# A change to a kernel

A Trainium2 kernel in Tile. Each change is traced through the code before it is run; then its result is given, and at the end why.

## The inputs

From the reference program:

~~~python
D_MODEL = 2048
BATCH = 1
SEQ = 256
DEPTH = 2
PLE_DIM = 256
MIX_WIDTH = D_MODEL
DN_WIDTH = MIX_WIDTH // 2
HG_WIDTH = MIX_WIDTH - DN_WIDTH
DN_HEAD_DIM = 128
DN_HEADS = DN_WIDTH // DN_HEAD_DIM
HG_HEAD_DIM = 128
HG_HEADS = HG_WIDTH // HG_HEAD_DIM
CONV_WIDTH = 4
DN_CHUNK = 64
HG_CHUNK = 64
NORM_EPS = 1e-6
L2_EPS = 1e-6
SPLITS = (3 * DN_WIDTH, DN_WIDTH, DN_HEADS, DN_HEADS, HG_WIDTH, HG_WIDTH, HG_WIDTH, HG_WIDTH)
IN_WIDTH = sum(SPLITS)
kernel_name = "hybrid_gdn_hgrn2_parallel_heads"
_drawn_inputs = setup_inputs
def setup_inputs(seed: int = 0) -> dict:
    key = jax.random.key(seed)
    ks = jax.random.split(key, 16)
    f32 = jnp.float32
    x = jax.random.normal(ks[0], (BATCH, SEQ, D_MODEL), f32)
    p = jax.random.normal(ks[1], (DEPTH, BATCH, SEQ, PLE_DIM), f32)
    norm_w = 1.0 + 0.02 * jax.random.normal(ks[2], (DEPTH, D_MODEL), f32)
    w_in = jax.random.normal(ks[3], (DEPTH, D_MODEL, IN_WIDTH), f32) * D_MODEL ** -0.5
    dn_conv_w = jax.random.normal(ks[4], (DEPTH, CONV_WIDTH, 3 * DN_WIDTH), f32) * CONV_WIDTH ** -0.5
    dn_A_log = jnp.log(jax.random.uniform(ks[5], (DEPTH, DN_HEADS), f32, 1.0, 16.0))
    dt = jnp.exp(jax.random.uniform(ks[6], (DEPTH, DN_HEADS), f32, np.log(1e-3), np.log(1e-1)))
    dn_dt_bias = dt + jnp.log(-jnp.expm1(-dt))
    dn_norm_w = 1.0 + 0.02 * jax.random.normal(ks[7], (DEPTH, DN_HEAD_DIM), f32)
    hg_lb_logits = 0.5 * jax.random.normal(ks[8], (DEPTH, HG_WIDTH), f32)
    hg_norm_w = 1.0 + 0.02 * jax.random.normal(ks[9], (DEPTH, HG_HEAD_DIM), f32)
    w_out = jax.random.normal(ks[10], (DEPTH, MIX_WIDTH, D_MODEL), f32) * MIX_WIDTH ** -0.5
    w_ple_up = jax.random.normal(ks[11], (DEPTH, PLE_DIM, D_MODEL), f32) * PLE_DIM ** -0.5
    w_ple_gate = jax.random.normal(ks[12], (DEPTH, D_MODEL, D_MODEL), f32) * D_MODEL ** -0.5
    final_norm_w = 1.0 + 0.02 * jax.random.normal(ks[13], (D_MODEL,), f32)
    return {"x": x, "p": p, "norm_w": norm_w, "w_in": w_in, "dn_conv_w": dn_conv_w,
            "dn_A_log": dn_A_log, "dn_dt_bias": dn_dt_bias, "dn_norm_w": dn_norm_w,
            "hg_lb_logits": hg_lb_logits, "hg_norm_w": hg_norm_w, "w_out": w_out,
            "w_ple_up": w_ple_up, "w_ple_gate": w_ple_gate, "final_norm_w": final_norm_w}
def setup_inputs(seed=0):
    import zlib
    import numpy as np
    out = dict(_drawn_inputs(seed))
    spreads = {}
    factors = {'norm_w': 2.826,
     'dn_norm_w': 6.296,
     'hg_lb_logits': 3.452,
     'hg_norm_w': 6.043,
     'final_norm_w': 2.774}
    for name, (base, spread) in spreads.items():
        noise = np.random.default_rng([zlib.crc32(name.encode()), seed]).standard_normal(out[name].shape)
        drawn = base * np.exp(spread * noise) if base else spread * noise
        out[name] = __import__('jax').numpy.asarray(drawn.astype(out[name].dtype))
    for name, factor in factors.items():
        out[name] = (out[name] * factor).astype(out[name].dtype)
    return out
~~~

## The kernel

This version passes the check below. Parts that the changes do not touch are left out, as marked.

~~~python
from contextlib import ExitStack
import numpy as np
import concourse.bass as bass
import concourse.tile as tile
from concourse import mybir
from concourse._compat import with_exitstack
F32 = mybir.dt.float32
F32R = mybir.dt.float32r
I32 = mybir.dt.int32
AF = mybir.ActivationFunctionType
ALU = mybir.AluOpType
PSUM = bass.MemoryType.PSUM
DEPTH, D, T, KT = 2, 2048, 256, 16
NG = 4
PIECES = ((0, 1), (1, 2), (2, 4))
NWARM = 8
RUNS = slice(0, 256), slice(256, 512)
BIG = float(2.0 ** 60)
EPS = 1e-6
START = {"dq": 0, "dk": 1024, "dv": 2048, "dz": 3072, "ba": 4096, "hq": 4112, "hf": 5136, "hi": 6160, "hz": 7184}
def chunk_cols(chunk):
    return [(START[k], 16) if k == "ba" else (START[k] + 256 * g, 256) for k, g in chunk]
DELAY = {
# ... lines 24 to 27 left out
DELAY_AT = {
# ... lines 29 to 38 left out
def delay(kind, g, step):
    return DELAY_AT.get(f"{kind}{g}{step}", DELAY[kind][step])
def in_order():
    kq = lambda g: (("dk", g), ("dq", g))
    vz = lambda g: (("dv", g), ("dz", g))
    fq = lambda g: (("hf", g), ("hq", g))
    iz = lambda g: (("hi", g), ("hz", g))
    return [(("dz", 0), ("ba", 0)), kq(0), (("dv", 0),), fq(0), kq(1), vz(1), iz(0), fq(1), kq(2), vz(2), iz(1),
            kq(3), vz(3), fq(2), iz(2), fq(3), iz(3)]
OUT_KTS = (0, 1, 2, 3, 4, 5, 8, 9, 10, 11, 6, 7, 12, 13, 14, 15)
def stage_plan(what, l):
    chunks = in_order() if what == "in" else [(("out", c),) for c in range(4)] if what == "out" else \
        [(("gate", c),) for c in range(4)]
    kts = OUT_KTS if what == "out" else tuple(range(KT))
    order = [(c, kts[q:q + 4]) for q in range(0, KT, 4) for c in (0, 1)]
    order += [(c, kts[q:q + 4]) for c in range(2, len(chunks)) for q in range(0, KT, 4)]
    return chunks, order
def make_plan():
    steps, off = [], 0
    def add(what, l, c, cols, k, first, last):
        nonlocal off
        n = sum(w for _, w in cols)
        steps.append(dict(what=what, l=l, c=c, cols=cols, n=n, kts=k, off=off, first=first, last=last))
        off += 128 * n * len(k)
# ... lines 63 to 90 left out
PAR = {}
def _lay_params():
    off = 0
    for name, n in (("nw", DEPTH * KT), ("dnw", DEPTH), ("hnw", DEPTH), ("cw", DEPTH * 24 * 4),
                    ("alog", DEPTH * 16), ("dtb", DEPTH * 16), ("lbl", DEPTH * 8)):
        PAR[name] = (off, n)
        off += n
    return off
NPAR = _lay_params()
UNITS = (1, 2, 4, 8, 16, 32)
NMASK = 32 + 32 * len(UNITS)
# ... lines 102 to 118 left out
def trunk(ctx: ExitStack, tc: tile.TileContext, head, xT, x, pT, W, par, fw, cst, msk, eye, out):
    nc = tc.nc
    pool = lambda name, bufs, **kw: ctx.enter_context(tc.tile_pool(name=name, bufs=bufs, **kw))
    cp = pool("const", 1)
    hp = pool("hres", 1)
    ap_ = pool("acts", 13)
    wr = pool("wraw", 3)
    ws = pool("wsplit", 3)
    tp = pool("tmp", 6)
    mp = pool("mix", 1)
    sp = pool("small", 2)
    pd = pool("psd", 3, space=PSUM)
    pm = pool("psm", 5, space=PSUM)
    V, S, G = nc.vector, nc.scalar, nc.gpsimd
    WRAW = 3
    h = [hp.tile([128, 2, 512], F32, name=f"h{c}") for c in range(4)]
    pr = cp.tile([128, NPAR], F32, name="pr")
    cs = cp.tile([128, 832], F32, name="cs")
    ms = cp.tile([128, NMASK], I32, name="ms")
    def first(out, in_):
        tc.keep_in_program_order(nc.sync.dma_start(out=out, in_=in_))
    NNW = KT
    xt = [mp.tile([128, 1024 if k else 1024 + NNW], F32, tag="et" if k < 2 else "kq", name=f"xt{k}", bufs=2)
          for k in range(4)]
    def xk(k, n=1):
        o = (0 if k // 4 else NNW) + T * (k % 4)
        return xt[k // 4][:, o:o + T * n]
    def xT_(i, j):
        return xT[128 * T * i:128 * T * j].rearrange("(p f) -> p f", p=128)
    def x_(k):
        first(xt[k], xT_(4 * k, 4 * k + 4))
    def xtok(c):
        first(h[c], x[c])
    follow = {
        2: lambda: x_(1),
        4: lambda: x_(2),
        5: lambda: first(pr, par),
        7: lambda: x_(3),
        9: lambda: first(cs, cst),
        17: lambda: first(ms, msk),
        22: lambda: xtok(0),
        25: lambda: xtok(1),
        28: lambda: xtok(2),
        31: lambda: xtok(3),
    }
    def first_loads():
        s = steps[0]
        n = s["n"]
        raw = raws[0] = wr.tile([128, 1088], F32, tag="raw", name="raw0")
        first(xt[0][:, :NNW + T], head)
        for i, j in PIECES:
            tc.keep_in_program_order(nc.scalar.dma_start(
                out=raw[:, n * i:n * j], in_=W[128 * n * i:128 * n * j].rearrange("(p f) -> p f", p=128)))
            if i:
                first(xt[0][:, NNW + T * i:NNW + T * j], xT_(i, j))
        S.preload_act_table_set("natural_log_exp_and_others")
        V.memset(zeros.bitcast(F32), 0.0)
        warm(NWARM // 2)
        begun = warm(NWARM // 2)
        load(1, after=begun)
        load(2)
        state["loaded"] = 3
    zeros = cp.tile([128, 128], F32R, name="zeros")
    warm_ps = pm.tile([128, 512], F32, tag="m", name="warm")
    def warm(n):
        return [PE.matmul(warm_ps, zeros, zeros.unsqueeze(1).to_broadcast([128, 4, 128]), start=True, stop=True)
                for _ in range(n)][0]
    def first_prep():
        n = steps[0]["n"]
        raw = raws.pop(0)
        w = [ws.tile([128, 1088], F32R, tag=t, name=t + "0") for t in ("whi", "wlo")]
        a = [[ap_.tile([128, 2 * T], F32R, tag=t, name=f"n0{t}{kp}") for t in ("ahi", "alo")] for kp in range(2)]
        for k in range(4):
            kp, sl, x, sc = k // 2, slice(T * (k % 2), T * (k % 2) + T), xk(k), xt[0][:, k:k + 1]
            wsl = slice(n * k, n * k + n)
            S.activation(a[kp][0][:, sl], x, AF.Copy, scale=sc)
            S.activation(w[0][:, wsl], raw[:, wsl], AF.Copy)
            V.scalar_tensor_tensor(a[kp][1][:, sl], x, sc, a[kp][0][:, sl].bitcast(F32), ALU.mult, ALU.subtract)
            V.tensor_tensor(w[1][:, wsl], raw[:, wsl], w[0][:, wsl].bitcast(F32), ALU.subtract)
        ready[0] = [(w[0][:, n * k:n * k + n], w[1][:, n * k:n * k + n]) for k in range(4)]
        state["prepped"] = 1
        return [tuple(t) for t in a]
    ident, ones, SL, UI = (cs[:, 128 * j:128 * j + 128] for j in range(4))
    keep, ident64 = cs[:, 512:768], cs[:, 768:832]
    epsc = cp.tile([128, 1], F32, name="epsc")
    G.memset(epsc, EPS)
    lnhd = cp.tile([128, 1], F32, name="lnhd")
    G.memset(lnhd, float(-0.5 * np.log(128.0)))
    onec = cp.tile([128, 1], F32, name="onec")
    G.memset(onec, 1.0)
    dr = pool("scratch", 1, space=bass.MemoryType.DRAM)
    d2 = dr.tile([66048], F32, name="d2")
    dfull = lambda d: d.rearrange("(i x) -> i x", i=4)[:, 0:16384].rearrange("i (p c) -> p i c", c=128)
    ddiag = lambda d: d.rearrange("(q x) -> q x", q=32)[:, 0:2048].rearrange("q (s f) -> q s f", s=16)[:, :, 0:16]
    SLr = cp.tile([128, 128], F32R, name="SLr")
    hA = cp.tile([128, 4, 128], F32, name="hA")
    def clear_scratch():
        V.tensor_copy(SLr, SL)
        G.memset(hA[64:128, :, 0:64], 0.0)
        zero = tp.tile([128, 512], F32, tag="tmp", name="zero")
        G.memset(zero, 0.0)
        tc.keep_in_program_order(nc.scalar.dma_start(out=dfull(d2), in_=zero.rearrange("p (i c) -> p i c", i=4)))
    def P(name, i, n=1):
        o = PAR[name][0] + i
        return pr[:, o:o + n]
    def bc(ap, n):
        return ap.unsqueeze(2).to_broadcast([ap.shape[0], ap.shape[1], n])
    def bc1(ap, n):
        return ap.unsqueeze(1).to_broadcast([ap.shape[0], n, ap.shape[1]])
    negA = cp.tile([128, DEPTH * 16], F32, name="negA")
    lb = cp.tile([128, DEPTH, 8], F32, name="lb")
    oml = cp.tile([128, DEPTH, 8], F32, name="oml")
    def gate_constants():
        S.activation(negA, P("alog", 0, DEPTH * 16), AF.Exp)
        V.tensor_scalar(negA, negA, -1.0, None, ALU.mult)
        lg = [P("lbl", 8 * l, 8) for l in range(DEPTH)]
        mx = sp.tile([128, 8], F32, tag="lb0", name="mx")
        V.tensor_tensor(mx, lg[0], lg[1], ALU.max)
        ee = sp.tile([128, DEPTH, 8], F32, tag="lb1", name="ee")
        for l in range(DEPTH):
            V.tensor_tensor(ee[:, l], lg[l], mx, ALU.subtract)
        S.activation(ee, ee, AF.Exp)
        den = sp.tile([128, 8], F32, tag="lb2", name="den")
        V.tensor_tensor(den, ee[:, 0], ee[:, 1], ALU.add)
        V.reciprocal(den, den)
        for l in range(DEPTH):
            V.tensor_tensor(ee[:, l], ee[:, l], den, ALU.mult)
        V.tensor_tensor(lb[:, 0], ee[:, 0], ee[:, 0], ALU.subtract)
        V.tensor_tensor(lb[:, 1], ee[:, 0], ee[:, 1], ALU.add)
        V.tensor_tensor(lb[:, 1], lb[:, 1], ee[:, 0], ALU.subtract)
        V.tensor_scalar(oml, lb, -1.0, 1.0, ALU.mult, ALU.add)
    class PEOrder:
        def matmul(self, *a, **k):
            return tc.keep_in_program_order(nc.tensor.matmul(*a, **k))
        def transpose(self, *a, **k):
            return tc.keep_in_program_order(nc.tensor.transpose(*a, **k))
    PE = PEOrder()
    live = []
    def spawn(gen):
        live.append([gen, 0])
        advance(live[-1])
    def advance(job):
        try:
            while True:
                r = next(job[0])
                if not callable(r) or not r():
                    job[1] = r
                    return
        except StopIteration:
            live.remove(job)
    def tick():
        for job in list(live):
            if callable(job[1]):
                if job[1]():
                    advance(job)
            else:
                job[1] -= 1
                if job[1] <= 0:
                    advance(job)
    steps, _ = make_plan()
    raws, ready = {}, {}
    LOOK, LOAD = 2, 4
    state = dict(next=0, loaded=0, prepped=0)
    def load(n, after=None):
        s = steps[n]
        f = s["n"] * len(s["kts"])
        raw = raws[n] = wr.tile([128, 1088], F32, tag="raw", name=f"raw{n}")
        i = nc.sync.dma_start(out=raw[:, :f], in_=W[s["off"]:s["off"] + 128 * f].rearrange("(p f) -> p f", p=128))
        if n <= 17:
            tc.keep_in_program_order(i)
        if after is not None:
            tc.add_manual_dep(i.ins, after.ins.name, mybir.DependencyInfo(
                mybir.DependencyClass.Sync, mybir.DependencyReason.DATA), reason="later")
        if n in follow:
            follow[n]()
    def prep(n):
        s = steps[n]
        f = s["n"] * len(s["kts"])
        raw = raws.pop(n)
        if n >= len(steps) - 2:
            ready[n] = [split(raw[:, 512 * j:512 * j + 512], j, None, f"w{n}") for j in range(2)]
            return
        hi = ws.tile([128, 1088], F32R, tag="whi", name=f"whi{n}")
        lo = ws.tile([128, 1088], F32R, tag="wlo", name=f"wlo{n}")
        w = f // 4 if n < 2 else f
        parts = [slice(j, j + w) for j in range(0, f, w)]
        for sl in parts:
            S.activation(hi[:, sl], raw[:, sl], AF.Copy)
        for sl in parts:
            V.tensor_tensor(lo[:, sl], raw[:, sl], hi[:, sl].bitcast(F32), ALU.subtract)
        ready[n] = [(hi[:, j * s["n"]:(j + 1) * s["n"]], lo[:, j * s["n"]:(j + 1) * s["n"]]) for j in range(len(s["kts"]))]
    def ahead(n):
        while state["loaded"] < min(len(steps), n + 1 + LOAD) or state["prepped"] < min(len(steps), n + 1 + LOOK):
            if state["loaded"] < min(len(steps), n + 1 + LOAD, state["prepped"] + WRAW):
                load(state["loaded"])
                state["loaded"] += 1
            else:
                prep(state["prepped"])
                state["prepped"] += 1
    def products(n, m, psums, act, js=range(4), run=None, parts=range(3)):
# ... lines 319 to 326 left out
        for j, (hi, lo) in enumerate(ready[n]):
# ... lines 328 to 332 left out
            for i, (a, b) in enumerate(((ah, hi), (ah, lo), (al, hi))):
                if i not in parts:
                    continue
                PE.matmul(o, a, b[:, cols], start=(s["first"] and j == 0 and i == 0),
                          stop=(s["last"] and j == len(ready[n]) - 1 and i == 2))
    def run_step(psums, act):
# ... lines 339 to 356 left out
    def tmp(name, shape=(128, 512)):
        return tp.tile([128, 512], F32, tag="tmp", name=name)
    def sigmoid(dst, src, e=None):
        if e is None:
            S.activation(dst, src, AF.Exp, scale=-1.0)
            V.tensor_scalar(dst, dst, BIG, 1.0, ALU.min, ALU.add)
        else:
            S.activation(e, src, AF.Exp, scale=-1.0)
            V.tensor_scalar(e, e, BIG, None, ALU.min)
            V.tensor_scalar(dst, e, 1.0, None, ALU.add)
        S.activation(dst, dst, AF.Ln)
        S.activation(dst, dst, AF.Exp, scale=-1.0)
    def ev(name):
        return mp.tile([128, 512], F32, tag="ev", name=name, bufs=1)
    def small(tag, n=4):
        return sp.tile([128, n], F32, tag=tag, name=tag)
    def split(src, kp, scales, name):
        hi = ap_.tile([128, 2 * T], F32R, tag="ahi", name=f"{name}hi{kp}")
        lo = ap_.tile([128, 2 * T], F32R, tag="alo", name=f"{name}lo{kp}")
        if scales is None:
            S.activation(hi, src, AF.Copy)
            V.tensor_tensor(lo, src, hi.bitcast(F32), ALU.subtract)
            return hi, lo
        w = 2 * T // len(scales)
        for j, sc in enumerate(scales):
            S.activation(hi[:, w * j:w * j + w], src[:, w * j:w * j + w], AF.Copy, scale=sc)
        for j, sc in enumerate(scales):
            sl = slice(w * j, w * j + w)
            V.scalar_tensor_tensor(lo[:, sl], src[:, sl], sc, hi[:, sl].bitcast(F32), ALU.mult, ALU.subtract)
        return hi, lo
    def norm_scales(l, kp):
        return [P("nw", l * KT + 2 * kp + j) for j in range(2)]
    def turn(c, name, scales):
        out = []
        for half in range(2):
            ps = pm.tile([128, 512], F32, tag="m", name=f"{name}t{c}{half}")
            for j in range(2):
                for m in range(2):
                    k = 2 * half + j
                    PE.transpose(ps[:, 256 * j + 128 * m:256 * j + 128 * m + 128], h[c][:, m, 128 * k:128 * k + 128], ident)
            out.append(split(ps, 2 * c + half, scales(2 * c + half), name))
        return out
    first_ss = []
    def first_squares(kp):
        sq = mp.tile([128, 512], F32, tag="R", name=f"x2{kp}", bufs=2) if not kp else tmp(f"x2{kp}")
        S.activation(sq, xk(2 * kp, 2), AF.Square)
        if kp:
            V.tensor_tensor(first_ss[0], first_ss[0], sq, ALU.add)
        else:
            first_ss.append(sq)
    def first_rt():
        ps = pm.tile([128, 512], F32, tag="m", name="x2s")
        for m in range(2):
            for j in range(2):
                PE.matmul(ps[:, m:m + 1], first_ss[0][:, 256 * j + 128 * m:256 * j + 128 * m + 128], onec,
                          start=j == 0, stop=j == 1)
        return rms_token(ps[:, 0:2], slice(0, 2), "s0")
    def rms_token(ss, ms, name):
        small2 = lambda x: mp.tile([128, 2], F32, tag=x, name=name + x, bufs=2)[:, ms]
        r, x, t = small2("rt"), small2("rtx"), small2("rtt")
        V.tensor_scalar(x, ss, 1.0 / D, EPS, ALU.mult, ALU.add)
        return rsqrt_newton(r, x, t)
    def rsqrt_newton(r, x, t):
        S.activation(r, x, AF.Ln)
        S.activation(r, r, AF.Exp, scale=-0.5)
        V.tensor_tensor(t, r, r, ALU.mult)
        V.scalar_tensor_tensor(t, t, -0.5, x, ALU.mult, ALU.mult)
        V.scalar_tensor_tensor(r, t, 1.5, r, ALU.add, ALU.mult)
        return r
    class Stat:
        def __init__(self, name):
            self.name = name
            self.ss = mp.tile([128, 2, 4], F32, tag="ss", name=name + "ss", bufs=2)
        def add(self, c, m):
            S.activation(tmp(self.name + f"sq{c}{m}"), h[c][:, m], AF.Square,
                         accum_out=self.ss[:, m, c:c + 1])
        def cols(self):
            x = mp.tile([128, 2], F32, tag="ssum", name=self.name + "sum", bufs=2)
            V.tensor_reduce(x.unsqueeze(2), self.ss, mybir.AxisListType.X, ALU.add)
            return rms_token(x, slice(0, 2), self.name)
    def mix(tag, n, bufs, name):
        return mp.tile([128, n], F32, tag=tag, name=name, bufs=bufs)
    def v4(ap):
        return ap.rearrange("p (a b) -> p a b", b=128)
    def head_norm(o, f, sz, nw, kp, y, name, wait):
        yt = tmp(name + "yt")
        for i in range(4):
            hh, t = divmod(i, 2)
            V.scalar_tensor_tensor(v4(yt)[:, i], o[:, i], f[:, i:i + 1],
                                   sz[:, 256 * t + 128 * hh:256 * t + 128 * hh + 128], ALU.mult, ALU.mult)
        yield wait
        ps = pm.tile([128, 512], F32, tag="m", name=name + "yp")
        for i in range(4):
            PE.transpose(ps[:, 128 * i:128 * i + 128], v4(yt)[:, i], ident)
        y[kp] = split(ps, kp, [nw], name)
    def gate_z(ps, c0, rt, name):
        zs = ev(name + "zs")
        for t in range(2):
            S.activation(zs[:, 256 * t:256 * t + 256], ps[t][:, c0:c0 + 256], AF.Copy, scale=rt[:, t:t + 1])
        sz = mix("sz", 512, 3, name + "sz")
        sigmoid(sz, zs)
        G.tensor_tensor(sz, zs, sz, ALU.mult)
        return sz
    def evict(ps, c0, n, rt, name):
        et = mix("et", 1024, 2, name + "et")[:, :2 * n].rearrange("p (t n) -> p t n", t=2)
        for t in range(2):
            S.activation(et[:, t], ps[t][:, c0:c0 + n], AF.Copy, scale=rt[:, t:t + 1])
        return et
    def turned(et, c0, name):
        ps = pm.tile([128, 512], F32, tag="m", name=name)
        for i in range(4):
            hh, t = divmod(i, 2)
            PE.transpose(ps[:, 128 * i:128 * i + 128], et[:, t, c0 + 128 * hh:c0 + 128 * hh + 128], ident)
        return ps
    def rms_factor(f, ss):
        S.activation(f, ss, AF.Ln, scale=1.0 / 128, bias=epsc)
        S.activation(f, f, AF.Exp, scale=-0.5)
    class DN:
        def __init__(self, l, g, row, y):
            self.l, self.g, self.row, self.y = l, g, row, y
            self.n, self.done = f"dn{l}{g}", set()
        def after(self, x):
            return lambda: x in self.done
        def wait(self, step):
            return delay("d", self.g, step)
        def dz(self, ps, c0):
            self.sz = gate_z(ps, c0, self.row.rt, self.n)
            self.done.add("z")
            yield 1
        def decay(self):
            g, n = self.g, self.n
            self.beta = self.row.beta[:, 4 * g:4 * g + 4]
            gg = self.row.gg[:, 4 * g:4 * g + 4]
            ugs = []
            for j in range(2):
                ug = tp.tile([128, 512], F32R, tag="tmp", name=n + f"ug{j}")
                G.tensor_tensor(v4(ug), bc1(UI, 4), bc(self.row.gp[j][:, 4 * g:4 * g + 4].bitcast(F32), 128), ALU.mult)
                ugs.append(ug)
            yield self.wait("D")
            pD = pm.tile([128, 512], F32, tag="m", name=n + "pD")
            for j in range(2):
                PE.matmul(pD, SLr, ugs[j], start=j == 0, stop=j == 1)
            self.Dt = mix("Dt", 512, 1, n + "Dt")
            S.activation(self.Dt, pD, AF.Exp)
            pG = pm.tile([128, 512], F32, tag="m", name=n + "pG")
            PE.matmul(pG[:, :2], UI, gg[:, 1::2], start=True, stop=True)
            self.eG, self.neG = small("eG", 2), small("neG", 2)
            S.activation(self.eG, pG[:, :2], AF.Exp)
            V.tensor_scalar(self.neG, self.eG, -1.0, None, ALU.mult)
            self.done.add("D")
        def conv(self, ps, which):
            l, g, n = self.l, self.g, self.n + "qkv"[which]
            ac = tmp(n + "ac")
            w0 = lambda m: (l * 24 + which * 8 + 2 * g + m) * 4
            for m in range(2):
                sl = slice(256 * m, 256 * m + 256)
                S.activation(ac[:, sl], ps[:, sl], AF.Copy, scale=P("cw", w0(m) + 3))
            for m in range(2):
                for j in (2, 1, 0):
                    a = ac[:, 256 * m + 3 - j:256 * m + 256]
                    V.scalar_tensor_tensor(a, ps[:, 256 * m:256 * m + 253 + j], P("cw", w0(m) + j), a, ALU.mult, ALU.add)
            sg = tmp(n + "sg")
            sigmoid(sg, ac)
            return ac, sg
        def conv_silu_kq(self, ps, which, w):
            ac, sg = self.conv(ps, which)
            for hh in range(2):
                V.tensor_tensor(self.kq[:, hh, :, w, :], v4(ac[:, 256 * hh:256 * hh + 256]),
                                v4(sg[:, 256 * hh:256 * hh + 256]), ALU.mult)
        def stat(self, w, name):
            ps = pm.tile([128, 512], F32, tag="m", name=self.n + name)
            for i in range(4):
                PE.transpose(ps[:, 128 * i:128 * i + 128], self.kq[:, i // 2, i % 2, w, :], ident)
            ss = small(name)
            for i in range(4):
                S.activation(sp.tile([128, 128], F32, tag="junk", name="junk", bufs=1), ps[:, 128 * i:128 * i + 128],
                             AF.Square, accum_out=ss[:, i:i + 1])
            return ps, ss
        def dkdq(self, ps, c0):
            n = self.n
            et = evict(ps, c0, 512, self.row.rt, n + "kq")
            yield self.wait("c")
            pk, pq = turned(et, 0, n + "pkc"), turned(et, 256, n + "pqc")
            self.kq = mix("kq", 1024, 2, n + "kq").rearrange("p (h t w c) -> p h t w c", h=2, t=2, w=2)
            self.conv_silu_kq(pk, 1, 0)
            spawn(self.k_side())
            self.conv_silu_kq(pq, 0, 1)
            spawn(self.q_side())
        def k_side(self):
# ... lines 546 to 548 left out
            pk, ss = self.stat(0, "ssk")
            self.ktail = mix("ktail", 256, 1, n + "kt")
            V.tensor_tensor(v4(self.ktail), v4(pk)[:, 0::2], v4(self.Dt)[:, 0::2, 127:128].to_broadcast([128, 2, 128]),
                            ALU.mult)
# ... lines 553 to 562 left out
        def q_side(self):
            n, kq = self.n, self.kq
            yield self.wait("q")
            yield self.after("k")
            Bt = self.Bt = v4(mix("Bt", 512, 1, n + "Bt"))
            self.QK = v4(mix("QK", 512, 2, n + "QK"))
            Dt = v4(self.Dt)
            for hh in range(2):
                pg = pm.tile([128, 512], F32, tag="m", name=n + f"pg{hh}")
                for t in range(2):
                    PE.matmul(pg[:, 256 * t:256 * t + 256], kq[:, hh, t, 0, :],
                              kq[:, hh, t, :, :].rearrange("p w c -> p (w c)"), start=True, stop=True)
                for t in range(2):
# ... lines 576 to 580 left out
            d1 = dr.tile([66048], F32, tag="dB", name=n + "d1", bufs=2)
            nc.scalar.dma_start(out=dfull(d1), in_=Bt)
            fx = tmp(n + "fx")[0:32].rearrange("q (w a b) -> q w a b", w=2, a=16)
            F, X = fx[:, 0], fx[:, 1]
            nc.scalar.dma_start(out=X, in_=eye)
# ... lines 586 to 595 left out
            for c in range(1, 16):
                pr_ = sp.tile([32, 15, 15], F32, tag="prod", name=n + f"pr{c}", bufs=1)
                i = V.tensor_tensor(pr_[:, :c, :c], X[:, :c, :c], bc1(F[:, :c, c], c), ALU.mult)
                if c == 1:
                    tc.keep_in_program_order(i)
                V.tensor_reduce(X[:, :c, c:c + 1], pr_[:, :c, :c], mybir.AxisListType.X, ALU.add)
            nc.scalar.dma_start(out=ddiag(d2), in_=X)
            Tt = self.Tt = v4(mix("Tt", 512, 1, n + "Tt"))
            nc.scalar.dma_start(out=Tt, in_=dfull(d2))
            yield self.wait("T")
            Tn = tmp(n + "T16")
            tc.keep_in_program_order(V.transpose(Tn, Tt.rearrange("p a b -> p (a b)")))
            yield self.wait("t16")
            pp = pm.tile([128, 512], F32, tag="m", name=n + "pp16")
            two = lambda ap: ap.rearrange("p (b c) -> p b c", b=2)
            for i in range(4):
                for b in (0, 64):
                    PE.matmul(pp[b:b + 64, 32 * i:32 * i + 32], Bt[b:b + 64, i, b:b + 64],
                              two(v4(Tn)[b:b + 64, i, b:b + 64])[:, :, 0:16], start=True, stop=True)
            Pp = tmp(n + "P16")
            S.copy(Pp[:, :256].rearrange("p (a w b) -> p a w b", w=2, b=16),
                   pp[:, :128].rearrange("p (a b) -> p a b", b=16).unsqueeze(2).to_broadcast([128, 8, 2, 16]))
            yield self.wait("p16")
            px = pm.tile([128, 512], F32, tag="m", name=n + "px16")
            for i in range(4):
                for b in (0, 64):
                    PE.matmul(px[b:b + 64, 32 * i:32 * i + 32], Pp[b:b + 64, 64 * i:64 * i + 64],
                              two(Tt[b:b + 64, i, b:b + 64])[:, :, 16:32], start=True, stop=True)
            for b in (0, 64):
                V.copy_predicated(Tt[b:b + 64, :, b:b + 64].rearrange("p i (b c) -> p i b c", b=2)[:, :, :, 16:32],
                                  bc1(ms[b:b + 64, 0:32], 4).rearrange("p i (b c) -> p i b c", b=2),
                                  px[b:b + 64, :128].rearrange("p (i b c) -> p i b c", i=4, b=2))
            Tn = tmp(n + "T32")
            for b in (0, 64):
                V.transpose(v4(Tn)[b:b + 32, :, 0:32], Tt[b:b + 32, :, b:b + 32])
            yield self.wait("t32")
            pp = pm.tile([128, 512], F32, tag="m", name=n + "pp32")
            for i in range(4):
                for b in (0, 64):
                    PE.matmul(pp[b + 32:b + 64, 32 * i:32 * i + 32], Bt[b:b + 32, i, b + 32:b + 64],
                              v4(Tn)[b:b + 32, i, 0:32], start=True, stop=True)
            Pp = tmp(n + "P32")
            for b in (0, 64):
                S.copy(Pp[b + 32:b + 64, :128], pp[b + 32:b + 64, :128])
            yield self.wait("p32")
            px = pm.tile([128, 512], F32, tag="m", name=n + "px32")
            for i in range(4):
                for b in (0, 64):
                    PE.matmul(px[b:b + 32, 32 * i:32 * i + 32], Pp[b + 32:b + 64, 32 * i:32 * i + 32],
                              Tt[b + 32:b + 64, i, b + 32:b + 64], start=True, stop=True)
            for b in (0, 64):
                S.copy(Tt[b:b + 32, :, b + 32:b + 64], px[b:b + 32, :128].rearrange("p (a b) -> p a b", b=32))
            Tn = tmp(n + "T64")
            V.transpose(Tn[0:64], Tt[0:64].rearrange("p a b -> p (a b)"))
            V.memset(v4(Tn)[0:32, :, 32:64], 0.0)
# ... lines 651 to 653 left out
            pp = pm.tile([128, 512], F32, tag="m", name=n + "pp64")
            for i in range(4):
                PE.matmul(pp[64:128, 64 * i:64 * i + 64], Bt[0:64, i, 64:128], v4(Tn)[0:64, i, 0:64],
                          start=True, stop=True)
            Pp = tmp(n + "P64")
            S.copy(Pp[64:128, :256], pp[64:128, :256])
            yield self.wait("p64")
            px = pm.tile([128, 512], F32, tag="m", name=n + "px64")
            for i in range(4):
                PE.matmul(px[0:64, 64 * i:64 * i + 64], Pp[64:128, 64 * i:64 * i + 64], Tt[64:128, i, 64:128],
                          start=True, stop=True)
            S.copy(Tt[0:64, :, 64:128], px[0:64, :256].rearrange("p (a b) -> p a b", b=64))
            self.done.add("T")
        def dv(self, ps, c0):
            n, kq, g = self.n, self.kq, self.g
            et = evict(ps, c0, 256, self.row.rt, n + "v")
            yield self.wait("c")
            ac, sg = self.conv(turned(et, 0, n + "pvc"), 2)
            V.tensor_tensor(ac, ac, sg, ALU.mult)
            yield self.wait("v")
            yield self.after("k")
            pv = pm.tile([128, 512], F32, tag="m", name=n + "pv")
            for i in range(4):
                PE.transpose(pv[:, 128 * i:128 * i + 128], ac[:, 128 * i:128 * i + 128], ident)
            R = v4(mix("R", 512, 2, n + "R"))
            V.tensor_tensor(R, v4(pv), bc(self.invn, 128), ALU.mult)
            yield self.after("T")
            yield self.wait("z0")
            v1 = v4(mix("v1", 512, 1, n + "v1"))
            pz = pm.tile([128, 512], F32, tag="m", name=n + "pz0")
            for hh in range(2):
                PE.matmul(pz[:, 128 * hh:128 * hh + 128], self.Tt[:, 2 * hh], R[:, 2 * hh], start=True, stop=True)
            V.tensor_tensor(v1[:, 0::2], v4(pz)[:, 0:2], bc(self.b[:, 0::2], 128), ALU.mult)
            yield self.wait("S")
            pS = pm.tile([128, 512], F32, tag="m", name=n + "pS")
            for hh in range(2):
                PE.matmul(pS[:, 128 * hh:128 * hh + 128], v4(self.ktail)[:, hh], v1[:, 2 * hh], start=True, stop=True)
            St = v4(mix("St", 256, 1, n + "St"))
            S.copy(St, v4(pS)[:, 0:2])
            yield self.wait("w")
            pw = pm.tile([128, 512], F32, tag="m", name=n + "pw")
            for hh in range(2):
                for w in range(2):
                    PE.matmul(pw[:, 256 * hh + 128 * w:256 * hh + 128 * w + 128], kq[:, hh, 1, w, :], St[:, hh],
                              start=True, stop=True)
            for hh in range(2):
                V.scalar_tensor_tensor(R[:, 2 * hh + 1], pw[:, 256 * hh:256 * hh + 128], self.neG[:, hh:hh + 1],
                                       R[:, 2 * hh + 1], ALU.mult, ALU.add)
            qs = v4(mix("qs", 256, 1, n + "qs"))
            V.tensor_tensor(qs, v4(pw)[:, 1::2], bc(self.eG, 128), ALU.mult)
            yield self.wait("z1")
            pz = pm.tile([128, 512], F32, tag="m", name=n + "pz1")
            for hh in range(2):
                PE.matmul(pz[:, 128 * hh:128 * hh + 128], self.Tt[:, 2 * hh + 1], R[:, 2 * hh + 1], start=True, stop=True)
            V.tensor_tensor(v1[:, 1::2], v4(pz)[:, 0:2], bc(self.b[:, 1::2], 128), ALU.mult)
            yield self.wait("o")
            po = pm.tile([128, 512], F32, tag="m", name=n + "po")
            for i in range(4):
                PE.matmul(po[:, 128 * i:128 * i + 128], self.QK[:, i], v1[:, i], start=True, stop=True)
            o = v4(tmp(n + "o"))
            S.copy(o[:, 0::2], v4(po)[:, 0::2])
            V.tensor_tensor(o[:, 1::2], v4(po)[:, 1::2], qs, ALU.add)
            ss = small("sso")
            for i in range(4):
                S.activation(sp.tile([128, 128], F32, tag="junk", name="junk", bufs=1), o[:, i], AF.Square,
# ... lines 719 to 725 left out
    class HG:
        def __init__(self, l, g, row, y):
            self.l, self.g, self.row, self.y = l, g, row, y
            self.n, self.done = f"hg{l}{g}", set()
        def after(self, x):
            return lambda: x in self.done
        def wait(self, step):
            return delay("h", self.g, step)
        def hi(self, ps, c0):
            self.v = mix("iv", 512, 2, self.n + "iv")
            for t in range(2):
                S.activation(self.v[:, 256 * t:256 * t + 256], ps[t][:, c0:c0 + 256], AF.Copy, scale=self.row.rt[:, t:t + 1])
            self.done.add("i")
            yield 1
        def hfhq(self, ps, c0):
            et = evict(ps, c0, 512, self.row.rt, self.n + "fq")
            yield self.wait("c")
            spawn(self.f_side(turned(et, 0, self.n + "pf")))
            spawn(self.q_side(turned(et, 256, self.n + "pq")))
        def f_side(self, fs):
            l, g, n = self.l, self.g, self.n
            e, sg = tmp(n + "fe"), tmp(n + "fsg")
            sigmoid(sg, fs, e)
            self.k = mix("hk", 512, 1, n + "k")
            for m in range(2):
                sl = slice(256 * m, 256 * m + 256)
                hd = 2 * g + m
                V.scalar_tensor_tensor(self.k[:, sl], e[:, sl], oml[:, l, hd:hd + 1], sg[:, sl], ALU.mult, ALU.mult)
                S.activation(sg[:, sl], sg[:, sl], AF.Ln, scale=oml[:, l, hd:hd + 1], bias=lb[:, l, hd:hd + 1])
            self.G = mix("hG", 512, 1, n + "G")
            for m in range(2):
                sl = slice(256 * m, 256 * m + 256)
# ... lines 758 to 760 left out
        def q_side(self, qr):
            l, g, n = self.l, self.g, self.n
            q8 = mix("hq", 768, 1, n + "q").rearrange("p (a c) -> p a c", c=96)
            q = q8[:, :, 0:64]
            sg = tmp(n + "qsg")
            sigmoid(sg, qr)
            c64 = lambda ap: ap.rearrange("p (a c) -> p a c", c=64)
# ... lines 768 to 773 left out
            def hq(u):
                if u < 64:
                    return q.rearrange("p a (n c b) -> p a n c b", c=2, b=u)[:, :, :, 1]
                return q.rearrange("p (n c a) b -> p n c a b", c=2, a=u // 64)[:, :, 1]
            def factors(us):
                X = mix("hX", 1024, 2, n + f"X{us[0]}")[:, :512 * len(us)]
# ... lines 780 to 798 left out
            def products(us, xs, pa, o=0):
                for j, (u, x) in enumerate(zip(us, xs)):
                    for i in range(4):
                        for b in (0, 64):
                            xb = x[:, i, b:b + 64]
                            c = o + 128 * j + 32 * i
                            PE.matmul(pa[b:b + 64, c:c + 32], xb,
                                      xb.rearrange("p (n a b) -> p n a b", a=2, b=u)[:, :, 1], start=True, stop=True)
            def place(us, ws):
                for u, w in zip(us, ws):
                    mo = 32 + 32 * UNITS.index(u)
                    mk = ms[:, mo:mo + 32].rearrange("p (n b) -> p n b", b=u)
                    V.copy_predicated(Ad.rearrange("p i (n a b) -> p i n a b", a=2, b=u)[:, :, :, 1],
                                      mk.unsqueeze(1).to_broadcast([128, 4, 32 // u, u]),
                                      w.rearrange("p i (n b) -> p i n b", b=u))
            bank = lambda x: pm.tile([128, 512], F32, tag="m", name=n + "pa" + x)
# ... lines 815 to 823 left out
            yield self.wait("a")
            Ad = mix("hAd", 256, 1, n + "Ad").rearrange("p (i c) -> p i c", i=4)
            pa = bank("1")
            for i in range(4):
                for b in (0, 64):
                    PE.matmul(pa[b:b + 64, 96 * i:96 * i + 96], k4[:, i, b:b + 64], q8[:, 2 * i + b // 64, :],
                              start=True, stop=True)
            nxt = factors((4, 8))
# ... lines 832 to 844 left out
            for i in range(4):
                PE.matmul(pa[0:64, 64 * i:64 * i + 64], xs[0][:, i, 0:64], xs[0][:, i, 64:128], start=True, stop=True)
            for hh in range(2):
                PE.matmul(pa[:, 256 + 128 * hh:384 + 128 * hh], xs[1][:, 2 * hh], xs[1][:, 2 * hh + 1],
                          start=True, stop=True)
            A = hA
            for b in (0, 64):
                S.copy(A[b:b + 64, :, b:b + 64], Ad[b:b + 64])
            S.copy(A[0:64, :, 64:128], pa[0:64, :256].rearrange("p (a b) -> p a b", b=64))
            Ax = v4(mix("hAx", 256, 1, n + "Ax"))
            S.copy(Ax, v4(pa)[:, 2:4])
            yield self.wait("o")
            yield self.after("i")
            po = pm.tile([128, 512], F32, tag="m", name=n + "po")
            for hh in range(2):
                vv = lambda t: self.v[:, 256 * t + 128 * hh:256 * t + 128 * hh + 128]
                PE.matmul(po[:, 256 * hh:256 * hh + 128], A[:, 2 * hh], vv(0), start=True, stop=True)
                PE.matmul(po[:, 256 * hh + 128:256 * hh + 256], A[:, 2 * hh + 1], vv(1), start=True, stop=False)
                PE.matmul(po[:, 256 * hh + 128:256 * hh + 256], Ax[:, hh], vv(0), start=False, stop=True)
            self.o = v4(mix("ho", 512, 3, n + "o"))
            S.copy(self.o, v4(po))
            ss = small("hsso")
            for i in range(4):
                S.activation(sp.tile([128, 128], F32, tag="junk", name="junk", bufs=1), self.o[:, i], AF.Square,
                             accum_out=ss[:, i:i + 1])
            self.f = sp.tile([128, 4], F32, tag="hfo", name=n + "f", bufs=4)
            rms_factor(self.f, ss)
            self.done.add("o")
        def hz(self, ps, c0):
            g = self.g
            sz = gate_z(ps, c0, self.row.rt, self.n)
            yield self.wait("y")
            yield self.after("o")
            yield from head_norm(self.o, self.f, sz, P("hnw", self.l), 4 + g, self.y, self.n, self.wait("yp"))
    def banks(name, c):
        return [pm.tile([128, 512], F32, tag="m", name=f"{name}_{m}") if c == 1 and m else
                pd.tile([128, 512], F32, tag="d", name=f"{name}_{m}") for m in range(2)]
    class Row:
        rt = beta = gg = gp = None
    def write_gates(row, ps, l):
        ba = sp.tile([128, 2, 8, 2], F32, tag="ba", name=f"ba{l}")
        for t in range(2):
            V.tensor_scalar(ba[:, :, :, t], ps[t][:, 256:272].rearrange("p (a b) -> p a b", b=8), row.rt[:, t:t + 1],
                            None, ALU.mult)
        b, a = (ba[:, i].rearrange("p h t -> p (h t)") for i in range(2))
        beta = row.beta = small("beta", 16)
        S.activation(beta, b, AF.Exp, scale=-1.0)
# ... lines 892 to 896 left out
        S.activation(ax, ax, AF.Exp, scale=-1.0)
# ... lines 898 to 902 left out
        row.gp = [sp.tile([128, 16], F32R, tag=f"gp{j}", name=f"gp{j}{l}") for j in range(2)]
        V.tensor_copy(row.gp[0], gg)
        V.tensor_tensor(row.gp[1], gg, row.gp[0].bitcast(F32), ALU.subtract)
    def after_out(c, ps, hact, l):
        for m in range(2):
            V.tensor_tensor(h[c][:, m], ps[m], h[c][:, m], ALU.add)
        yield delay("b", c, "o")
        hact[2 * c:2 * c + 2] = turn(c, f"g{l}", lambda kp: None)
    def after_gate(c, ps, up, act, st, l):
        t = [tmp(f"pg{l}{c}{m}") for m in range(2)]
        for m in range(2):
            S.activation(t[m], ps[m], AF.Exp, scale=-1.0)
# ... lines 915 to 925 left out
        if l + 1 < DEPTH:
            yield delay("b", c, "g")
            act[2 * c:2 * c + 2] = turn(c, f"n{l + 1}", lambda kp: norm_scales(l + 1, kp))
    class Finish:
        def __init__(self, m, ps, up, st):
            self.m, self.ps, self.up = m, ps[m] if isinstance(ps[m], list) else [ps[m], ps[m]], up[m]
            sm = lambda tag, n=1: sp.tile([128, n], F32, tag=tag, name=f"{tag}{m}")
            self.t = tmp(f"pg{DEPTH - 1}3{m}")
            self.pre, self.r, self.u = sm("fpre"), sm("fr"), sm("fu")
            self.s3 = sm("fs3", 2)
            V.tensor_reduce(self.pre.unsqueeze(2), st.ss[:, m:m + 1, 0:3], mybir.AxisListType.X, ALU.add)
            V.tensor_scalar(self.pre, self.pre, 1.0 / D, EPS, ALU.mult, ALU.add)
        def gate(self, *js):
            t = self.t
            for j in js:
                S.activation(t[:, RUNS[j]], self.ps[j][:, RUNS[j]], AF.Exp, scale=-1.0)
                V.tensor_scalar(t[:, RUNS[j]], t[:, RUNS[j]], BIG, 1.0, ALU.min, ALU.add)
            for j in js:
                S.activation(t[:, RUNS[j]], t[:, RUNS[j]], AF.Ln)
            for j in js:
                S.activation(t[:, RUNS[j]], t[:, RUNS[j]], AF.Exp, scale=-1.0)
        def add(self, j):
            t, x = self.t[:, RUNS[j]], h[3][:, self.m, RUNS[j]]
            V.tensor_tensor(t, self.up[:, RUNS[j]], t, ALU.mult)
            V.tensor_tensor(x, x, t, ALU.add)
            pinned(V.tensor_tensor_reduce(t, x, x, 1.0 / D, (self.pre, self.s3[:, 0:1])[j], ALU.mult, ALU.add,
                                          accum_out=self.s3[:, j:j + 1]))
        def rt(self):
            rsqrt_newton(self.r, self.s3[:, 1:2], self.u)
        def scale(self, c, engine, dma):
            x = h[c][:, self.m]
            if c == 3:
                pinned(V.scalar_tensor_tensor(x, x, self.r, fwt[1][:, 512:1024], ALU.mult, ALU.mult))
            elif engine is S:
                S.activation(x, x, AF.Copy, scale=self.r)
            else:
                V.tensor_scalar(x, x, self.r, None, ALU.mult)
            dma.dma_start(out=out[self.m, c], in_=x)
    pinned = tc.keep_in_program_order
    def last_norm(half0, half1):
        half0.gate(0, 1)
        half0.add(0)
        half0.add(1)
        half0.rt()
        half1.gate(0)
        half0.scale(2, V, nc.sync)
# ... lines 972 to 976 left out
        half0.scale(1, S, nc.sync)
        half1.rt()
        half1.scale(0, S, nc.scalar)
        half1.scale(2, V, nc.sync)
        half1.scale(1, S, nc.scalar)
        half1.scale(3, V, nc.sync)
    def pairs_ready(a, kts):
        return all(a[k // 2] is not None for k in kts)
    act = [None] * (KT // 2)
    first_loads()
    for l in range(DEPTH):
# ... lines 988 to 994 left out
        ps = {}
# ... lines 996 to 1008 left out
        for c, k4 in order:
# ... lines 1010 to 1015 left out
            for q in range(0, 4, w):
# ... lines 1017 to 1024 left out
                if c == 0 and k4[0] == 12:
# ... lines 1026 to 1028 left out
                    else:
                        row.rt = st.cols()
                while not pairs_ready(act, k4[q:q + w]):
                    tick()
                if l == 0 and c == 1 and k4[0] == 12 and q == 2:
                    row.rt = first_rt()
                    finish_chunk(0)
                s = run_step(ps[c], act)
# ... lines 1037 to 1041 left out
        ps = {}
        for c, k4 in order:
# ... lines 1044 to 1051 left out
            if c == 2 and k4[0] == OUT_KTS[0]:
                pin = tmp(f"pin{l}")
                nc.scalar.dma_start(out=pin.rearrange("p (j t) -> p j t", j=2), in_=pT[l])
                pact = [split(pin, 0, None, f"p{l}")]
        if l + 1 == DEPTH:
            fwt = [mix("kq", 1024, 2, f"fw{j}") for j in range(2)]
            for j in range(2):
                nc.scalar.dma_start(out=fwt[j], in_=fw[j])
# ... lines 1060 to 1062 left out
        ps = {}
        for c, k4 in order:
            if c not in ps:
                ps[c] = banks(f"gate{l}{c}", c)
                if l + 1 == DEPTH and c == 3:
                    ps[c][1] = [ps[c][1], pm.tile([128, 512], F32, tag="m", name="gaterun")]
            for q in (0, 2):
                end = l + 1 == DEPTH and c == 3
                if k4[q + 1] == KT - (9 if end else 1):
                    up = [pm.tile([128, 512], F32, tag="m", name=f"up{l}{c}{m}") for m in range(2)]
# ... lines 1073 to 1092 left out
def kernel(**inputs):
# ... lines 1094 to 1116 left out
    aps = [nc.dram_tensor(n, v.shape, mybir.dt.from_np(v.dtype), kind="ExternalInput").ap() for n, v in arrays.items()]
    o = nc.dram_tensor("out_0_dram", (2, 4, 128, 512), F32, kind="ExternalOutput").ap()
# ... lines 1119 to 1124 left out
~~~

## The check

Each version is built for the chip and then run in the instruction-level simulator with its race detector on. The run must end, and the outputs must be finite and agree with the reference within bounds. A version can fail by a data race, a semaphore race, a deadlock, NaN or inf, wrong values, a read of memory that it has not written, or a refusal by the build. The simulator fills memory that was never written with NaN and refuses most reads of bytes that still belong to an earlier tile. Tile gives a tile its slot at its first write; tiles of one tag take their slots in the order in which the code first writes them, while other ready work may be reordered; a deadlock over slots is found when the kernel is built.

## Change 1, to the kernel above

~~~diff
--- before.py
+++ after.py
@@ -200,6 +200,8 @@
         return [tuple(t) for t in a]
     ident, ones, SL, UI = (cs[:, 128 * j:128 * j + 128] for j in range(4))
     keep, ident64 = cs[:, 512:768], cs[:, 768:832]
+    identr = cp.tile([128, 128], F32R, name="identr")
+    S.copy(identr, ident)
     epsc = cp.tile([128, 1], F32, name="epsc")
     G.memset(epsc, EPS)
     lnhd = cp.tile([128, 1], F32, name="lnhd")
@@ -252,6 +254,8 @@
             return tc.keep_in_program_order(nc.tensor.matmul(*a, **k))
         def transpose(self, *a, **k):
             return tc.keep_in_program_order(nc.tensor.transpose(*a, **k))
+        def turn(self, out, in_):
+            return tc.keep_in_program_order(nc.tensor.transpose(out.bitcast(F32R), in_, identr))
     PE = PEOrder()
     live = []
     def spawn(gen):
@@ -458,15 +462,18 @@
         G.tensor_tensor(sz, zs, sz, ALU.mult)
         return sz
     def evict(ps, c0, n, rt, name):
-        et = mix("et", 1024, 2, name + "et")[:, :2 * n].rearrange("p (t n) -> p t n", t=2)
+        et = mp.tile([128, 1024], F32R, tag="et", name=name + "et", bufs=2)[:, :2 * n]
+        et = et.rearrange("p (t n) -> p t n", t=2)
         for t in range(2):
-            S.activation(et[:, t], ps[t][:, c0:c0 + n], AF.Copy, scale=rt[:, t:t + 1])
+            e = tmp(name + f"e{t}")[:, :n]
+            S.activation(e, ps[t][:, c0:c0 + n], AF.Copy, scale=rt[:, t:t + 1])
+            nc.scalar.dma_start(out=et[:, t].bitcast(F32), in_=e)
         return et
     def turned(et, c0, name):
         ps = pm.tile([128, 512], F32, tag="m", name=name)
         for i in range(4):
             hh, t = divmod(i, 2)
-            PE.transpose(ps[:, 128 * i:128 * i + 128], et[:, t, c0 + 128 * hh:c0 + 128 * hh + 128], ident)
+            PE.turn(ps[:, 128 * i:128 * i + 128], et[:, t, c0 + 128 * hh:c0 + 128 * hh + 128])
         return ps
     def rms_factor(f, ss):
         S.activation(f, ss, AF.Ln, scale=1.0 / 128, bias=epsc)
~~~

### Trace

1. The diff, hunk by hunk.
   - Hunk 1: new const tile `identr`, [128, 128] F32R, in `cp` (1 buf), filled by `S.copy(identr, ident)`. `ident` is `cs[:, 0:128]`.
   - Hunk 2: new method `turn`, a TensorE transpose with the PSUM output bitcast to F32R and `identr` as its identity.
   - Hunk 3: in `evict`, `et` becomes F32R, still tag "et", 1024 columns, 2 bufs. Each half t is scaled into a `tmp` tile (tag "tmp", 6 bufs), then moved by `nc.scalar.dma_start` into `et[:, t].bitcast(F32)`.
   - Hunk 4: `turned` calls `PE.turn` instead of `PE.transpose(..., ident)`. Its banks remain tag "m".

2. Space. `identr` costs 128 * 4 = 512 bytes per partition. `et` was 1024 F32 = 4096 bytes and still is. The largest tile of tag "et" is `xt0`, 1024 + 16 columns = 4160 bytes, so the slot size is unchanged. The two `e` tiles use existing "tmp" slots. Growth is 512 bytes; the full total cannot be formed from the printed lines.

3. Engine and memory of each new operand. `S.copy` reads SBUF and writes SBUF, which ScalarE may do. The DMA goes SBUF to SBUF and touches no PSUM. It runs on the ACT queue, and source and destination are both F32 after the bitcast, so no cast is requested; the Trainium skill's "DMA: Bandwidth & Descriptors" ties casts to GpSimd only. With n = 512, `e` is [128, 512] and `et[:, t]` is [128, 512]; with n = 256, both are [128, 256]. Shapes match.

4. Shapes in `turned`. For `dkdq`, c0 = 0 and 256 with hh = 0, 1 give column starts 0, 128, 256, 384 within 512, for t = 0 and 1. For `dv`, n = 256 gives 0 and 128 within 256. The outputs are `ps[:, 0:128]` through `ps[:, 384:512]`, one 2 KiB bank. In, out and identity are all F32R, so the dtypes agree. Indices stay inside.

5. Could the DMA into `et` race with the PE read? The writer and the reader name the same tile `et`, through a slice and a bitcast, and Tile derives the semaphores from tile accesses. Each transpose waits for the full completion of the DMA into the half that it reads. The reuse of `e` by a later "tmp" tile waits on the DMA read through the release. No raw semaphore is involved.

6. Could two more "tmp" tiles close a slot cycle? In `evict`, `e0` is written by ACT, read by one DMA and then dead; `e1` likewise. Neither is held across a `yield`. Each needs a free slot among 6. Longer-held tiles are `ugs` (two, across the wait "D"), `fx`, `Tn` and `Pp`, each ending after a PE or DMA step. PE order is fixed, so a holder whose release needs a later PE instruction could matter; `ugs` are released by the pD matmuls. Whether those counts reach 6 at one `evict` depends on the left-out `run_step` and `finish_chunk`. No cycle is shown by the printed lines, so this remains a modest risk.

7. Is the value carried by the F32R transpose right? The `et` bytes arrive unrounded through a DMA. Whether a transpose of F32R passes all bits is something the Trainium skill says only in part: its PSUM page says transposes write the input dtype uncast. The identity holds 0 and 1, exact in any rounding. Nothing printed shows a loss here.

8. Who writes the bytes `identr` is made from, before its first read? The source is `ident`, from `ident, ones, SL, UI = (cs[:, 128 * j:128 * j + 128] for j in range(4))`, so partitions 0..127, columns 0..127 of `cs`. The writer of `cs` in the printed code is `9: lambda: first(cs, cst)` in `follow`. It is a lambda, traced only when `load(9)` reaches `if n in follow: follow[n]()`.

9. When does `load(9)` run against `S.copy(identr, ident)`? The new copy stands in the straight body of `trunk`, after the definition of `first_prep` and before `epsc`. Tracing order by hand:
   - `pr`, `cs`, `ms` are declared by `cp.tile`; nothing is written.
   - `xt` tiles are declared, helpers defined.
   - `S.copy(identr, ident)` is traced here.
   - `G.memset(epsc, EPS)`, `lnhd` and `onec` follow.
   - Much later, after `act = [None] * (KT // 2)`, `first_loads()` runs. It issues `head`, the raw pieces, `load(1)` and `load(2)`, and sets `loaded` to 3. `follow[2]` only calls `x_(1)`.
   - `load(9)` comes from `ahead`, which loads up to n + 1 + 4; it needs n of about 5.
   So the copy precedes the only visible write of `cs` by the whole setup, the first loads and several steps.

10. Could Tile place the copy behind the later DMA? Dependencies are recorded as instructions are traced: a read depends on earlier writes. At the copy there is no earlier write of `cs`, so there is no RAW edge. The later DMA into `cs` becomes a write after read and must wait for the copy. The order is therefore fixed the wrong way round: copy first, DMA second. No schedule repairs it.

11. Contrast with `SLr`. It is also an F32R copy of a slice of `cs`, but `V.tensor_copy(SLr, SL)` sits inside `clear_scratch`, a function whose body is traced only when called. The memsets beside the new line take constants and need no input. The new copy is the one unconditional setup line that reads `cs`.

12. What the read meets. A tile gets its slot at its first write, and `cs` has none when the copy reads it. The 512 bytes per partition were never written. If the read were let through, `identr` would hold the NaN fill, and no later line rewrites it. The unwritten read comes before any `PE.turn`.

13. Weighing. Steps 2 to 5 close on operands and tracked accesses. Step 6 leaves a possible slot squeeze and step 7 an open precision point, neither shown. Steps 8 to 12 give a fault certain on every schedule and met first: `S.copy(identr, ident)` reads `cs` before `first(cs, cst)` has been traced. The expected failure is a read of memory never written, with NaN as the alternative face if the read itself is tolerated.

Verdict before the run: it reads memory that it has not written, or goes out of bounds (chance of passing: 3 in 100).

### Result

The version read memory that it had not written, or went out of bounds.

~~~text
RuntimeError: Attempt to read data for sbuf tensor cs_90 (id: 11) accessed memory that's uninitialized
~~~

## Why change 1 failed

Another version passed the same check. Against the failing version:

~~~diff
--- before.py
+++ after.py
@@ -201,7 +201,6 @@
     ident, ones, SL, UI = (cs[:, 128 * j:128 * j + 128] for j in range(4))
     keep, ident64 = cs[:, 512:768], cs[:, 768:832]
     identr = cp.tile([128, 128], F32R, name="identr")
-    S.copy(identr, ident)
     epsc = cp.tile([128, 1], F32, name="epsc")
     G.memset(epsc, EPS)
     lnhd = cp.tile([128, 1], F32, name="lnhd")
@@ -216,6 +215,7 @@
     hA = cp.tile([128, 4, 128], F32, name="hA")
     def clear_scratch():
         V.tensor_copy(SLr, SL)
+        V.tensor_copy(identr, ident)
         G.memset(hA[64:128, :, 0:64], 0.0)
         zero = tp.tile([128, 512], F32, tag="tmp", name="zero")
         G.memset(zero, 0.0)
~~~

The message names `cs`, read while uninitialized. `S.copy(identr, ident)` stands in the straight body of `trunk`, and `ident` is `cs[:, 0:128]`. The only printed write of `cs` is `9: lambda: first(cs, cst)` in `follow`, which is traced only when `load(9)` runs. `first_loads()`, called far below, issues only loads 0, 1 and 2. At the copy no write of `cs` has been traced, so no dependency makes it wait. The later DMA into `cs` can only be ordered after this read, so the copy meets bytes that nothing has filled. The deciding rule, that Tile orders a read behind writes traced before it, comes from the language description of its access history; the refusal itself comes from the message.

The repair deletes the early `S.copy(identr, ident)` and puts `V.tensor_copy(identr, ident)` in `clear_scratch`, next to `V.tensor_copy(SLr, SL)`, which reads the same tile. This is a cure: the copy is traced where `cs` already has its writer. The call of `clear_scratch` is in left-out lines; the passing run shows that it comes late enough. A chip would be harmed too (not run): `identr` would take whatever SBUF held, nothing rewrites it, and every `PE.turn` would be given that in place of an identity.

The trace in hindsight. Steps 8 to 10 decided it: the copy is traced before the lambda that loads `cs`, so the edge between them can only be write after read. Step 12 rightly put the unwritten read before any `PE.turn`.

Step 8 holds: "partitions 0..127, columns 0..127 of `cs`" agrees with j = 0. Step 9 holds: with `LOAD` 4, `ahead(n)` reaches load 9 once n + 5 is at least 10, so n = 5. Step 2 holds: 1040 columns are 4160 bytes, and `identr` adds 512.

Step 6 rested on the left-out `run_step` and `finish_chunk`; step 7 was left open. Step 6 also listed the long-held "tmp" tiles too short: `ac` in `dv` is held across `yield self.wait("v")` and `yield self.after("k")`, and `yt` in `head_norm` across `yield wait`. The passing version keeps the same `evict`, `turn` and F32R `et`, so both doubts are settled for build, race detector and bounds in the simulator, not for the chip.

To carry over. When a change adds a setup copy from a slice of a constant tile, find the line that writes that tile and check that it is traced before the copy, especially where the load is a lambda run later.
